# A change to a kernel

A Trainium2 kernel in Tile. Each change is traced through the code before it is run; then its result is given, and at the end why.

## The inputs

From the reference program:

~~~python
D_MODEL = 1024
BATCH = 1
SEQ = 512
DEPTH = 2
N_MIXERS = 2
N_GLA_LAYERS = (DEPTH + 1) // 2
N_SB_LAYERS = DEPTH // 2
D_FF = 2816
EPS = 1e-6
GLA_HEADS = 4
GLA_DK = D_MODEL // 2
GLA_DV = D_MODEL
GLA_HK = GLA_DK // GLA_HEADS
GLA_HV = GLA_DV // GLA_HEADS
GLA_GATE_RANK = 16
GLA_GATE_TAU = 16.0
GLA_CHUNK = 64
GLA_IN_COLS = GLA_DK + GLA_DK + GLA_DV + GLA_DV + GLA_GATE_RANK
SB_HEADS = 16
SB_HD = D_MODEL // SB_HEADS
SB_QBLOCK = 128
SB_IN_COLS = 3 * D_MODEL
kernel_name = "hybrid_gla_stickbreaking_macaron"
_drawn_inputs = setup_inputs
def setup_inputs(seed: int = 0) -> dict:
    key = jax.random.key(seed)
    ks = jax.random.split(key, 24)
    f32 = jnp.float32
    def nrm(k, shape, fan_in, gain=1.0):
        return jax.random.normal(k, shape, f32) * (gain * fan_in ** -0.5)
    def gain(k, shape):
        return 1.0 + 0.02 * jax.random.normal(k, shape, f32)
    return {
        "x": jax.random.normal(ks[0], (BATCH, SEQ, D_MODEL), f32),
        "ffn1_norm": gain(ks[1], (DEPTH, D_MODEL)),
        "ffn1_w_gate": nrm(ks[2], (DEPTH, D_MODEL, D_FF), D_MODEL),
        "ffn1_w_up": nrm(ks[3], (DEPTH, D_MODEL, D_FF), D_MODEL),
        "ffn1_w_down": nrm(ks[4], (DEPTH, D_FF, D_MODEL), D_FF),
        "mix_norm": gain(ks[5], (DEPTH, D_MODEL)),
        "ffn2_norm": gain(ks[6], (DEPTH, D_MODEL)),
        "ffn2_w_gate": nrm(ks[7], (DEPTH, D_MODEL, D_FF), D_MODEL),
        "ffn2_w_up": nrm(ks[8], (DEPTH, D_MODEL, D_FF), D_MODEL),
        "ffn2_w_down": nrm(ks[9], (DEPTH, D_FF, D_MODEL), D_FF),
        "gla_w_in": nrm(ks[10], (N_GLA_LAYERS, D_MODEL, GLA_IN_COLS), D_MODEL),
        "gla_w_gk2": nrm(ks[11], (N_GLA_LAYERS, GLA_GATE_RANK, GLA_DK), GLA_GATE_RANK),
        "gla_b_gk": 0.1 * jax.random.normal(ks[12], (N_GLA_LAYERS, GLA_DK), f32),
        "gla_o_norm": gain(ks[13], (N_GLA_LAYERS, GLA_HV)),
        "gla_w_out": nrm(ks[14], (N_GLA_LAYERS, GLA_DV, D_MODEL), GLA_DV),
        "sb_w_in": nrm(ks[15], (N_SB_LAYERS, D_MODEL, SB_IN_COLS), D_MODEL),
        "sb_w_out": nrm(ks[16], (N_SB_LAYERS, D_MODEL, D_MODEL), D_MODEL),
        "final_norm": gain(ks[17], (D_MODEL,)),
    }
def setup_inputs(seed=0):
    import zlib
    import numpy as np
    out = dict(_drawn_inputs(seed))
    spreads = {}
    factors = {'ffn1_norm': 3.835, 'ffn2_norm': 5.783, 'gla_o_norm': 15.75, 'final_norm': 8.246}
    for name, (base, spread) in spreads.items():
        noise = np.random.default_rng([zlib.crc32(name.encode()), seed]).standard_normal(out[name].shape)
        drawn = base * np.exp(spread * noise) if base else spread * noise
        out[name] = __import__('jax').numpy.asarray(drawn.astype(out[name].dtype))
    for name, factor in factors.items():
        out[name] = (out[name] * factor).astype(out[name].dtype)
    return out
~~~

## The kernel

This version passes the check below. Parts that the changes do not touch are left out, as marked.

~~~python
from contextlib import ExitStack
import numpy as np
import concourse.bass as bass
import concourse.tile as tile
from concourse import mybir
from concourse.masks import make_identity
from concourse._compat import with_exitstack
F32 = mybir.dt.float32
F32R = mybir.dt.float32r
BF16 = mybir.dt.bfloat16
U8 = mybir.dt.uint8
I32 = mybir.dt.int32
AF = mybir.ActivationFunctionType
ALU = mybir.AluOpType
PSUM = bass.MemoryType.PSUM
P = 128
T = 512
D = 1024
KD = D // P
# ... lines 20 to 26 left out
def decoder(ctx: ExitStack, tc: tile.TileContext, a: dict, out: bass.AP):
# ... lines 28 to 30 left out
    np_ = ctx.enter_context(tc.tile_pool(name="np", bufs=8))
    wp = ctx.enter_context(tc.tile_pool(name="wp", bufs=4))
    sp = ctx.enter_context(tc.tile_pool(name="sp", bufs=1))
    pp = ctx.enter_context(tc.tile_pool(name="pp", bufs=1, space=PSUM))
    banks = {"a": 2, "z": 3, "t": 2, "o": 1}
    order = "aazzztto"
    turn_ = [0]
    def psum(name, tag=None):
        if tag is None:
            tag = order[turn_[0] % 8]
            turn_[0] += 1
        return pp.tile([P, T], F32, tag=tag, bufs=banks[tag], name=name)
# ... lines 43 to 50 left out
    def two(m):
        return m.rearrange("p (h n) -> p n h", h=2)
    def four(m):
        return m.rearrange("p (h t n) -> p t n h", h=2, t=2)
    def pairs(ps):
        return ps.rearrange("p (n h) -> p n h", h=2)
    def quads(ps):
        return ps.rearrange("p (t n h) -> p t n h", t=2, h=2)
    def back_by(ps, u):
        return ps.rearrange("p (m u) -> p u m", u=u)
    def like(x, u):
        return x.rearrange("p (u m) -> p u m", u=u)
    def mm2(ps, l, r, first, last):
        mm(pairs(ps), l, two(r), first, last)
    def mm3(ps, wh, wl, mh, ml, first, last, o=pairs, m=two):
        ps, mh, ml = o(ps), m(mh), m(ml)
# ... lines 67 to 100 left out
    class Feed:
# ... lines 102 to 117 left out
        def step(self, n=1):
            while n > 0:
                if self.cur is None:
                    self.cur = self.start()
                if next(self.cur, self) is self:
                    self.cur = None
                else:
                    n -= 1
# ... lines 126 to 135 left out
    feed = Feed()
# ... lines 137 to 152 left out
    def tok(w, c0, evac, tag=None):
# ... lines 154 to 173 left out
    def back(w, r0, nf, hs, scale, nxt, late=0, tags=(None,) * 8):
# ... lines 175 to 249 left out
    def back_tok(w, r0, nf, hs, done):
# ... lines 251 to 256 left out
        def body(W):
            for i in range(NT):
                for dh in range(2):
                    ps = psum("ps_bt")
                    for f in range(nf):
                        wh, wl = W[dh * (nf // 2) + f // 2]
                        hh, hl = (quads(t)[:, i % 2, :, i // 2] for t in hs[f])
# ... lines 264 to 269 left out
    st = {}
# ... lines 271 to 278 left out
    def prep(k, gi):
        if k == 0:
            st["nh"], st["nl"] = [None] * KD, [None] * KD
        g = gT[:, gi * KD + k : gi * KD + k + 1]
        h = np_.tile([P, T], F32R, tag="xh", name="xh")
        l = np_.tile([P, T], F32R, tag="xl", name="xl")
        nc.scalar.activation(h, xs[k], AF.Copy, scale=g)
        nc.vector.scalar_tensor_tensor(
            out=l, in0=xs[k], scalar=g, in1=h.bitcast(F32), op0=ALU.mult, op1=ALU.subtract
# ... lines 288 to 290 left out
    def stats_a(tag=None):
        if st["ss"] is None:
            sums = st["sums"]
        else:
            ps = psum("ps_st", tag)
# ... lines 296 to 298 left out
        st["r4"] = rstd(sums, NT)
    def rstd(sums, n, more=None):
        v = sp.tile([P, n], F32, tag="rv", bufs=2, name="rv")
        nc.vector.tensor_scalar(
            out=v, in0=sums, scalar1=0.0 if more is None else more, scalar2=D * EPS, op0=ALU.add, op1=ALU.add
        )
        y = sp.tile([P, n], F32, tag="r4", bufs=2, name="r4")
        q = sp.tile([P, n], F32, tag="rq", bufs=2, name="rq")
        c = float(D) ** 0.5
        if n > 1:
# ... lines 309 to 311 left out
            nc.vector.tensor_scalar(
                out=y.bitcast(I32), in0=q.bitcast(I32), scalar1=-1.0, scalar2=float(0x5F3759DF), op0=ALU.mult, op1=ALU.add
            )
            for k in (1.0, 1.0, c):
                nc.vector.tensor_tensor(out=q, in0=y, in1=y, op=ALU.mult)
                nc.vector.scalar_tensor_tensor(out=q, in0=q, scalar=-0.5 * k, in1=v, op0=ALU.mult, op1=ALU.mult)
                nc.vector.scalar_tensor_tensor(out=y, in0=q, scalar=1.5 * k, in1=y, op0=ALU.add, op1=ALU.mult)
# ... lines 319 to 322 left out
        nc.vector.tensor_scalar(out=q, in0=q, scalar1=-0.5 * c, scalar2=1.5 * c, op0=ALU.mult, op1=ALU.add)
        r4 = sp.tile([P, n], F32, tag="r4", bufs=2, name="r4")
        nc.vector.tensor_tensor(out=r4, in0=y, in1=q, op=ALU.mult)
        return r4
    def stats_b(tag=None, turned=False):
        ps = psum("ps_R", tag)
        dgs = sp.tile([P, T], F32, tag="ss", name="dg")
        for i in range(NT):
            dg = dgs[:, i * P : (i + 1) * P]
            nc.vector.tensor_scalar(
                out=dg, in0=ident, scalar1=st["r4"][:, i : i + 1], scalar2=None, op0=ALU.mult
            )
            mm(ps[:, i * P : (i + 1) * P], ones, dg, True, True)
        st["R"] = sp.tile([P, T], F32, tag="sq", name="R")
        nc.vector.tensor_copy(st["R"], ps)
# ... lines 338 to 340 left out
    def two_halves(between=None, n=2):
        feed.finish()
        g = [feed.start() for _ in range(n)]
        for i in range(3):
            for x in g:
                next(x, None)
            if i == 0 and between is not None:
# ... lines 348 to 351 left out
        for evac, ps in deferred:
# ... lines 353 to 357 left out
    def act(o, i, fn, **kw):
        with tc.issue_after(st["tab"]):
            st["last"] = nc.scalar.activation(o, i, fn, **kw).ins
    class FFN:
# ... lines 362 to 364 left out
        def __init__(self, wg, wu, wd, gi, nxt, first=False, last=False):
            self.gi, self.normed, self.first = gi, False, first
            self.evac_g_, self.evac_u_ = self.evac_g, lambda ps: self.evac_u(ps, 0)
            if first:
                self.NORMED = 8
            self.defer, self.gates = [], []
            self.lead = []
            self.hs = [[] for _ in self.GROUPS]
# ... lines 373 to 375 left out
            for group, (c0, c1) in enumerate(self.GROUPS):
                slots, put = 2 * (c1 - c0), 0
                for i in range(slots):
                    c, f = c0 + i // 2, i % 2
                    if f == 0:
                        g, u = Chunk(cols(wg, c * 256, 256), KD, 256), Chunk(cols(wu, c * 256, 256), KD, 256)
                    d = self.defer if i == 0 and c == 0 else None
                    f_ = f
                    if first and c == 0:
                        g, u = (Chunk(cols(w, f * P, P), KD, P) for w in (wg, wu))
# ... lines 386 to 390 left out
                    elif c not in self.SEVEN_UP:
                        feat(g, f_, self.evac_g, defer=self.defer if first and i == 1 else d, o=quads, m=four)
                    elif f == 0:
                        feat(g, 0, self.evac_g, o=quads, m=four), feat(g, 1, self.evac_g, o=quads, m=four)
                    if c not in self.SEVEN_UP:
                        feat(u, f_, lambda ps, h=group: self.evac_u(ps, h), defer=d, o=quads, m=four)
# ... lines 397 to 407 left out
                n = 2 * (c1 - c0)
                end = group + 1 == len(self.GROUPS)
                downs = [(wd, c0 * 256, n, self.hs[group], part, nxt if end else None) for part in range(n)]
            self.count = len(feed.q) - base
            if last:
                back_tok(wd, c0 * 256, n, self.hs[group], nxt)
# ... lines 414 to 417 left out
        def seven(self, ch, group=None):
            H = T // 2
            s12, v = [None], {}
            def sums_12(t):
                s = s12[0] = self.tp.tile([P, KD, P], F32, tag="s", bufs=4, name="s12")
                nc.vector.tensor_tensor(out=s[:, 0:4], in0=t[:, 0:4, P:], in1=t[:, 4:8, P:], op=ALU.add)
                nc.vector.tensor_tensor(out=s[:, 4:8], in0=s[:, 0:4], in1=t[:, 0:4, 0:P], op=ALU.subtract)
                return s
            def sums_34(t):
                s = self.tp.tile([P, KD, P], F32, tag="s", bufs=4, name="s34")
                nc.vector.tensor_tensor(out=s[:, 0:4], in0=t[:, 0:4, 0:P], in1=t[:, 0:4, P:], op=ALU.subtract)
                nc.vector.tensor_tensor(out=s[:, 4:8], in0=t[:, 4:8, 0:P], in1=s12[0][:, 4:8], op=ALU.subtract)
                return s
            def prod(o, w, w0, b, first=True):
                for j in range(4):
                    bh, bl = b(j)
                    wh, wl = w[0][:, w0 + j], w[1][:, w0 + j]
                    for n, (l_, r_) in enumerate(((wh, bh), (wl, bh), (wh, bl))):
                        nc.tensor.matmul(
                            pairs(o), l_, r_, start=first and j + n == 0, stop=j == 3 and n == 2, skip_group_check=True
# ... lines 438 to 442 left out
            def add(o, x, y):
                nc.vector.tensor_tensor(out=o, in0=x, in1=y, op=ALU.add)
            def left(o, w):
                if group is None:
# ... lines 447 to 449 left out
            def rest(o, c):
                if group is None:
                    st["silu"] = nc.scalar.activation(o[:, c:T], o[:, c:T], AF.Silu).ins
                    self.gates.append(o)
# ... lines 454 to 456 left out
            def body_1(W):
                ax, s = W
                v["w"], v["z"], v["q"] = psum("ps_w"), psum("ps_z"), psum("ps_q")
# ... lines 460 to 463 left out
                nc.scalar.copy(v["u2"], w)
                yield
                prod(z, s, 4, lambda j: self.t_half(1, j))
                add(v["u2"], z, v["u2"])
                yield
                prod(q, s, 0, lambda j: self.t_half(0, j))
                v["c5"] = part("c5")
                nc.scalar.copy(v["c5"], q)
                yield
                prod(w, ax, 4, half(4, 0), first=False)
                left(v["o"], w)
                yield
            def body_2(W):
# ... lines 477 to 481 left out
                add(u3, y, v["u2"])
                nc.vector.tensor_tensor(out=o1[:, H:T], in0=u3, in1=v["c5"], op=ALU.add)
                yield
                prod(q, s, 4, half(4, 1), first=False)
                add(o0[:, H:T], q, v["u2"])
                rest(o0, H)
                yield
                o = v["w"][:, H:T]
                prod(o, a22, 0, lambda j: self.t_half(3, j))
                add(o1[:, 0:H], o, u3)
                rest(o1, 0)
                yield
            feed.q.append(Entry([(ch, lambda t: t[:, :, 0:P], KD, P), (ch, sums_12, KD, P)], body_1))
            feed.q.append(Entry([(ch, sums_34, KD, P), (ch, lambda t: t[:, 4:8, P:], 4, P)], body_2))
        def t_half(self, i, j):
            h, l = self.ts[2 * j + i // 2]
            c = slice(i % 2 * 256, i % 2 * 256 + 256)
            return two(h[:, c]), two(l[:, c])
        def scaled(self, k):
            t = self.tp.tile([P, T], F32, tag="t", name="xn")
            g = gT[:, self.gi * KD + k : self.gi * KD + k + 1]
            nc.vector.scalar_tensor_tensor(
                out=t, in0=xs[k], scalar=g, in1=st["R"], op0=ALU.mult, op1=ALU.mult
            )
            return t
        def cut(self, h, l, t):
            nc.scalar.copy(h, t)
            nc.vector.tensor_tensor(out=l, in0=t, in1=h.bitcast(F32), op=ALU.subtract)
            return h, l
        def normed_input(self):
            self.n, self.ts = [None] * KD, [None] * KD
            H = T // 2
            def sub(o, p, q):
                nc.vector.tensor_tensor(out=o, in0=p, in1=q, op=ALU.subtract)
            def piece(j):
                x, y = self.scaled(j), self.scaled(j + 4)
                for k, t in ((j, x), (j + 4, y)):
                    h = self.hp.tile([P, T], F32R, tag="nh", bufs=8, name="nh")
                    l = self.hp.tile([P, T], F32R, tag="nl", bufs=8, name="nl")
# ... lines 521 to 531 left out
        def sums(self):
# ... lines 533 to 536 left out
            return [lambda i=i: piece(i) for i in range(KD)]
        def evac_g(self, ps):
# ... lines 539 to 542 left out
            self.gates.append(t)
# ... lines 544 to 549 left out
        def close(self, t, group):
            h = self.hp.tile([P, T], F32R, tag="hh", name="hh")
            l = self.hp.tile([P, T], F32R, tag="hl", name="hl")
            self.hs[group].append(self.cut(h, l, t))
        def run(self, between=None):
            with tc.tile_pool(name="hp", bufs=8, reuse_waits="tile") as self.hp, tc.tile_pool(
                name="tp", bufs=5, reuse_waits="tile"
            ) as self.tp:
                st["few"] = self.hp
                new_norm()
                if self.first:
                    with tc.manual_schedule():
                        feed.entries(1)
                        stats_b(turned=True)
                        flush(self.defer)
                else:
                    two_halves(stats_a)
                    stats_b(turned=True)
                    flush(self.defer)
# ... lines 569 to 578 left out
                if between is not None:
# ... lines 580 to 584 left out
    class GLA:
        def __init__(self, w_in, w_gk2, b_gk, og, w_out, nxt):
            self.w_in, self.w_gk2, self.b_gk, self.og = w_in, w_gk2, b_gk, og
            self.defer = []
            self.q, self.k, self.b, self.v = [None] * 4, [None] * 4, [None] * 4, []
            self.gn, self.on, self.hs = [None] * KD, [None] * KD, []
            chunks = [Chunk(cols(w_in, c * 256, 256), KD, 256) for c in range(4)]
            def qk(h):
                feat(chunks[h // 2], h % 2, lambda ps: self.evac_q(h, ps), "a", self.defer if h < 2 else None)
            def kk(h):
                feat(chunks[2 + h // 2], h % 2, lambda ps: self.evac_k(h, ps), "a" if h else "z")
            qk(0), qk(1), kk(0), kk(1), qk(2), qk(3), kk(2), kk(3)
            for c in range(4):
                tok(w_in, 1024 + c * 256, lambda i, ps, c=c: self.evac_v(c, i, ps), "a")
                ch = Chunk(cols(w_in, 2048 + c * 256, 256), KD, 256)
                for f in range(2):
                    feat(ch, f, lambda ps, j=2 * c + f: self.evac_g(j, ps), "a")
            back(w_out, 0, KD, self.hs, 1.0, nxt, late=2, tags=("a", "a", "z", "z", "z", "t", "t", "o"))
        def page(self, name):
            return self.qp.tile([P, T], F32, tag="q", name=name)
        def evac_q(self, h, ps):
            self.q[h] = self.page("q")
            nc.vector.scalar_tensor_tensor(
                out=like(self.q[h], 2),
                in0=back_by(ps, 2),
                scalar=float(P) ** -0.5,
                in1=like(st["R"], 2),
# ... lines 612 to 614 left out
        def evac_k(self, h, ps):
            self.k[h] = self.page("k")
            nc.vector.tensor_tensor(
                out=like(self.k[h], 2), in0=back_by(ps, 2), in1=like(st["R"], 2), op=ALU.mult
            )
        def evac_v(self, c, i, ps):
            nc.scalar.activation(
                like(self.v[i][:, c * 256 : c * 256 + 256], 2),
                back_by(ps, 2),
                AF.Copy,
                scale=st["r4"][:, i : i + 1],
            )
        def evac_g(self, j, ps):
            self.gn[j] = self.gp.tile([P, T], F32, tag="g", name="gn")
            nc.vector.tensor_tensor(
                out=like(self.gn[j], 2), in0=back_by(ps, 2), in1=like(st["R"], 2), op=ALU.mult
# ... lines 631 to 633 left out
            nc.scalar.activation(t, g, AF.Abs)
            act(t, t, AF.Exp, scale=-1.0)
            act(t, t, AF.Ln, bias=1.0)
            nc.vector.scalar_tensor_tensor(out=t, in0=g, scalar=0.0, in1=t, op0=ALU.min, op1=ALU.subtract)
            act(t, t, AF.Exp)
            nc.vector.tensor_tensor(out=g, in0=g, in1=t, op=ALU.mult)
        def gate_weights(self):
            def fold(x, y):
                nc.vector.tensor_tensor(out=x, in0=x, in1=y, op=ALU.add)
            gr = self.ep.tile([P, KD, 16], F32, tag="e", name="gr")
# ... lines 644 to 646 left out
            for u in range(2):
# ... lines 648 to 650 left out
                nc.scalar.copy(gs[:, :, 0:16], r)
                nc.vector.tensor_tensor(
                    out=gs[:, :, 32:48], in0=r, in1=gs[:, :, 0:16].bitcast(F32), op=ALU.subtract
# ... lines 654 to 660 left out
            self.w2 = [self.gp.tile([P, T], F32R, tag="g", name="w2" + t) for t in "hl"]
            nc.scalar.copy(self.w2[0], w2)
            nc.vector.tensor_tensor(
                out=self.w2[1][0:64], in0=w2[0:64], in1=self.w2[0][0:64].bitcast(F32), op=ALU.subtract
# ... lines 665 to 676 left out
            nc.vector.tensor_tensor(out=ey[:, 0:64], in0=ident[:, 0:64], in1=ident[:, 64:P], op=ALU.add)
            self.eye = self.ep.tile([P, 32], F32, tag="eye", bufs=1, name="eye")
            nc.vector.tensor_tensor(out=self.eye, in0=ey[:, 0:32], in1=ey[:, 32:64], op=ALU.add)
# ... lines 680 to 682 left out
        def gate_low(self):
            self.psg = psum("ps_gk", "z")
            for k in range(KD):
                mm(self.psg, self.gs[k], st["h"][k], k == 0, False)
                mm(self.psg, self.gs[k], st["l"][k], False, k == KD - 1)
        def gate_logits(self):
            g, ga, (wh, wl) = self.gf, self.ga, self.w2
            nc.vector.tensor_tensor(out=g[0:48], in0=self.psg[0:48], in1=st["R"][0:48], op=ALU.mult)
            nc.scalar.copy(ga[0:48], g[0:48])
            nc.vector.tensor_tensor(out=ga[64:112], in0=g[0:48], in1=ga[0:48].bitcast(F32), op=ALU.subtract)
            self.la = []
            for i in range(NT):
                ps = psum("ps_z", "z")
                s = slice(i * P, (i + 1) * P)
# ... lines 697 to 699 left out
                nc.scalar.activation(t, ps, AF.Abs)
                act(t, t, AF.Exp, scale=-1.0)
                act(t, t, AF.Ln, bias=1.0)
                nc.vector.scalar_tensor_tensor(
                    out=t, in0=ps, scalar=0.0, in1=t, op0=ALU.min, op1=ALU.subtract
                )
                self.la.append(t)
        def decay(self, h):
            ps = psum("ps_d", "t")
# ... lines 709 to 712 left out
        def levels(self, h):
            q, k, b = self.q[h], self.k[h], self.b[h]
            S = self.S[h] = self.Ss[h % 2]
            def prepare(B):
                def halves(t):
                    r = t.rearrange("p (n two c) -> p n two c", two=2, c=B)
# ... lines 719 to 721 left out
                ref = b0[:, :, B - 1 : B].to_broadcast([P, T // (2 * B), B])
                nc.vector.tensor_tensor(out=e0, in0=ref, in1=b0, op=ALU.subtract)
                nc.vector.tensor_tensor(out=e1, in0=b1, in1=ref, op=ALU.subtract)
                act(e, e, AF.Exp)
# ... lines 726 to 728 left out
            es = []
            for B in LEVELS:
                es.append(prepare(B))
                yield
            yield
            coarse, fine = psum("ps_S", "z"), psum("ps_C", "z")
            def tile_(ps, c0, j, l, r):
                n = 1
                for d in r.shape[1:]:
                    n *= d
                o = ps[j * 32 : j * 32 + 32, c0 : c0 + n]
                if len(r.shape) == 3:
                    o = o.rearrange("p (m c) -> p m c", c=r.shape[2])
                nc.tensor.matmul(o, l, r, start=True, stop=True, skip_group_check=True)
            with tc.manual_schedule(engines={mybir.EngineType.PE}):
                for i in range(NT):
                    c = i * P
                    for j, (li, m, n) in enumerate(((0, 64, 64), (0, 64, 64), (1, 96, 32))):
                        tile_(coarse, (0, 0, T // 2)[j] + i * n, j, es[li][:, c + j * 32 : c + j * 32 + 32], es[li][:, c + m : c + m + n])
                    tile_(coarse, T // 2 + i * 32, 0, es[1][:, c : c + 32], es[1][:, c + 32 : c + 64])
                for i in range(NT):
                    for j in range(NT):
                        c = slice(i * P + j * 32, i * P + j * 32 + 32)
                        tile_(fine, i * 32, j, k[:, c], q[:, c])
                for n, B in enumerate(FINE):
                    for i in range(NT):
                        for j in range(NT):
                            c = slice(i * P + j * 32, i * P + j * 32 + 32)
                            e = es[n + 2][:, c]
                            r = e.rearrange("p (m two c) -> p m two c", two=2, c=B)[:, :, 1, :]
                            tile_(fine, P + n * 64 + i * 16, j, e, r)
            C = self.hp.tile([P, NT, 32], F32, tag="C", bufs=1, name="C")
            nc.vector.tensor_tensor(
                out=C,
                in0=fine[:, 0:P].rearrange("p (n c) -> p n c", n=NT),
                in1=self.eye.unsqueeze(1).to_broadcast([P, NT, 32]),
                op=ALU.mult,
            )
            for n, B in enumerate(FINE):
                nc.vector.copy_predicated(
                    out=C.rearrange("p n (m two c) -> p n m two c", two=2, c=B)[:, :, :, 1, :],
                    mask=self.lvl[:, n * 16 : n * 16 + 16]
                    .rearrange("p (m c) -> p m c", c=B)
                    .unsqueeze(1)
                    .to_broadcast([P, NT, 16 // B, B]),
                    data=fine[:, P + n * 64 : P + n * 64 + 64].rearrange("p (n m c) -> p n m c", n=NT, c=B),
                )
            nc.scalar.copy(S[0:64, :, 64:P], coarse[0:64, 0 : T // 2].rearrange("p (n c) -> p n c", n=NT))
            for m in (0, 64):
                nc.scalar.copy(
# ... lines 779 to 781 left out
            for j in range(NT):
                s = slice(j * 32, j * 32 + 32)
                nc.vector.tensor_copy(S[s, :, s], C[s])
        def output(self, h):
            q, k, b, v, S = self.q[h], self.k[h], self.b[h], self.v, self.S[h]
            hp, ep = self.hp, self.ep
# ... lines 788 to 790 left out
            nc.vector.tensor_tensor(
                out=kd[:, 0:n3].rearrange("p (n s) -> p n s", n=3),
                in0=bl[:, 0:3].to_broadcast([P, 3, P]),
                in1=b[:, 0:n3].rearrange("p (n s) -> p n s", n=3),
                op=ALU.subtract,
            )
            act(kd[:, 0:n3], kd[:, 0:n3], AF.Exp)
            nc.vector.tensor_tensor(out=kd[:, 0:n3], in0=kd[:, 0:n3], in1=k[:, 0:n3], op=ALU.mult)
            eb = hp.tile([P, T], F32, tag="eb", name="eb")
            act(eb, b, AF.Exp)
            el = hp.tile([P, NT], F32, tag="el", name="el")
            act(el, bl.rearrange("p n o -> p (n o)"), AF.Exp)
            nc.vector.tensor_tensor(out=eb, in0=eb, in1=q, op=ALU.mult)
            yield
            ps = psum("ps_kd", "o")
            for i in range(3):
                s = slice(i * P, (i + 1) * P)
                nc.tensor.transpose(ps[:, s], kd[:, s], ident)
            kt = hp.tile([P, n3], F32, tag="kt", name="kt")
            nc.scalar.copy(kt, ps[:, 0:n3])
            yield
            sts = []
            for i in range(3):
                ps = psum("ps_s", "o")
                mm(ps[:, 0:256], kt[:, i * P : (i + 1) * P], v[i][:, h * 256 : h * 256 + 256], True, True)
                s = hp.tile([P, 256], F32, tag="st", bufs=6, name="st")
                if i == 0:
                    nc.vector.tensor_copy(s, ps[:, 0:256])
                else:
                    nc.vector.scalar_tensor_tensor(
                        out=s, in0=sts[-1], scalar=el[:, i : i + 1], in1=ps[:, 0:256], op0=ALU.mult, op1=ALU.add
                    )
                sts.append(s)
                yield
            po = []
            for vb in range(2):
                ps = psum("ps_o", "t")
                c0 = h * 256 + vb * P
                for i in range(NT):
                    s = slice(i * P, (i + 1) * P)
                    mm(ps[:, s], v[i][:, c0 : c0 + P], S[:, i], True, i == 0)
                    if i > 0:
                        mm(ps[:, s], sts[i - 1][:, vb * P : (vb + 1) * P], eb[:, s], False, True)
                po.append(ps)
# ... lines 835 to 838 left out
                else:
                    nc.vector.tensor_tensor(out=sq, in0=sq, in1=t, op=ALU.add)
                yield
            sh, sl = (ep.tile([P, T], F32R, tag="e", name="s" + t) for t in "hl")
            nc.scalar.copy(sh, sq)
            nc.vector.tensor_tensor(out=sl, in0=sq, in1=sh.bitcast(F32), op=ALU.subtract)
            yield
            ps = psum("ps_on", "o")
# ... lines 847 to 849 left out
            nc.vector.tensor_scalar(
                out=vv, in0=ps, scalar1=1.0 / 256, scalar2=EPS, op0=ALU.mult, op1=ALU.add
            )
            y = ep.tile([P, T], F32, tag="y", bufs=2, name="y")
            act(y, vv, AF.Ln)
            act(y, y, AF.Exp, scale=-0.5)
# ... lines 856 to 858 left out
            nc.vector.tensor_scalar(out=vv, in0=vv, scalar1=-0.5, scalar2=1.5, op0=ALU.mult, op1=ALU.add)
            nc.vector.tensor_tensor(out=y, in0=y, in1=vv, op=ALU.mult)
            for vb in range(2):
                j = h * 2 + vb
                t = self.page("on")
                nc.vector.scalar_tensor_tensor(
                    out=t, in0=po[vb], scalar=self.og[:, vb : vb + 1], in1=y, op0=ALU.mult, op1=ALU.mult
                )
                self.on[j] = t
            yield
        def close(self, h):
            for j in (2 * h, 2 * h + 1):
                nc.vector.tensor_tensor(out=self.on[j], in0=self.on[j], in1=self.gn[j], op=ALU.mult)
                hh = self.gp.tile([P, T], F32R, tag="g", name="oh")
                hl = self.qp.tile([P, T], F32R, tag="q", name="ol")
                nc.scalar.copy(hh, self.on[j])
                nc.vector.tensor_tensor(out=hl, in0=self.on[j], in1=hh.bitcast(F32), op=ALU.subtract)
                self.hs.append((hh, hl))
        def run(self):
            with ExitStack() as es:
                self.qp = es.enter_context(tc.tile_pool(name="qp", bufs=12, reuse_waits="tile"))
                self.gp = es.enter_context(tc.tile_pool(name="gp", bufs=8, reuse_waits="tile"))
                vp = es.enter_context(tc.tile_pool(name="vp", bufs=1, reuse_waits="tile"))
                self.hp = es.enter_context(tc.tile_pool(name="hp2", bufs=2, reuse_waits="tile"))
                self.ep = es.enter_context(tc.tile_pool(name="ep", bufs=4, reuse_waits="tile"))
                self.v = [vp.tile([P, D], F32, name=f"v{i}") for i in range(NT)]
                self.S = [None] * 4
                self.Ss = [vp.tile([P, NT, P], F32, name=f"S{i}") for i in range(2)]
                for S in self.Ss:
                    nc.gpsimd.memset(S, 0.0)
                new_norm()
                exp_ln_tables(st["silu"])
                self.gate_weights()
                self.one = vp.tile([P, P], F32R, name="one")
                nc.gpsimd.memset(self.one.bitcast(F32), 1.0)
                two_halves()
                stats_a("t")
                self.gate_low()
                feed.step(1)
                stats_b("t")
                flush(self.defer)
                feed.step(1)
                self.gate_logits()
                feed.entries(1)
                self.decay(0)
                self.decay(1)
                prev = None
                for h in range(4):
                    if h == 1:
                        self.decay(2)
                        self.decay(3)
                    for n, _ in enumerate(self.levels(h)):
                        feed.step(1)
                        if prev is not None and n >= 1:
                            next(prev, None)
                            if n == 4:
                                feed.step(1)
                    if prev is not None:
                        for n, _ in enumerate(prev):
                            if h < 3 or n == 0:
                                feed.step(1)
                        self.close(h - 1)
                    prev = self.output(h)
                while feed.pos < self.end:
                    feed.step(1)
                feed.finish()
                for n, _ in enumerate(prev):
                    if n < 6:
                        feed.step(1)
                self.close(3)
# ... lines 929 to 939 stand in the diff
                    ch = Chunk(cols(w_in, o + p * P, P), KD, P)
# ... lines 941 to 1008 stand in the diff
                        data1=l[:, c][:, ::-1],
                        initial=0.0,
# ... lines 1011 to 1024 stand in the diff
                    for i in range(j, NT):
                        yb, yc = self.BK[i]
                        nc.tensor.transpose(ps[:, c0 : c0 + P], ys[yb][:, yc + j * P : yc + (j + 1) * P], ident)
                        c0 += P
                t = self.hp.tile([P, w], F32, tag=f"w{bk}", name="wt")
                act(t, ps[:, 0:w], AF.Exp)
# ... lines 1031 to 1037 stand in the diff
                for e in range(2):
                    c = (2 * p + e) * 64
                    nc.tensor.matmul(
                        po[e * 64 : e * 64 + 64, j * P : T],
                        self.v[j][:, c : c + 64],
                        self.wt[p, e][bk][:, c0 : c0 + n],
                        start=j == 0,
                        stop=j == 3,
                    )
            h = self.op.tile([P, T], F32R, tag="oh", name="oh")
            l = self.op.tile([P, T], F32R, tag="ol", name="ol")
            nc.scalar.copy(h, po)
            nc.vector.tensor_tensor(out=l, in0=po, in1=h.bitcast(F32), op=ALU.subtract)
            self.hs.append((h, l))
        def run(self):
# ... lines 1053 to 1059 stand in the diff
                self.idb = vp.tile([P, P], BF16, name="idb")
                self.negm = vp.tile([P, P], BF16, name="negm")
                nc.vector.tensor_copy(self.idb, ident)
                nc.gpsimd.dma_start(self.negm, a["c_neg"])
                new_norm()
                exp_ln_tables(st["silu"])
                two_halves()
                stats_a("t")
                feed.step(2)
# ... lines 1069 to 1094 stand in the diff
    def ffn(n, i, gi, nxt, **kw):
        phases.append(FFN(a[f"ffn{n}_w_gate"][i], a[f"ffn{n}_w_up"][i], a[f"ffn{n}_w_down"][i], gi, nxt, **kw))
    xt = {}
    def to_tokens(tp):
        st["tp"] = tp
        fin = st["fin"] = tp.tile([P, D], F32, tag="s", bufs=4, name="fin")
        nc.gpsimd.dma_start(fin, a["final_norm"].partition_broadcast(P))
        for hf in range(2):
            ps = [psum("ps_T") for _ in range(NT)]
            for m in range(4):
                for i in range(NT):
                    nc.tensor.transpose(
                        ps[i][:, m * P : (m + 1) * P], xs[hf * 4 + m][:, i * P : (i + 1) * P], ident
                    )
            for i in range(NT):
                xt[i, hf] = xs[hf * 4 + i]
                nc.scalar.copy(xt[i, hf], ps[i])
    def last(dh, i, ps):
        x = xt[i, dh]
        nc.vector.scalar_tensor_tensor(
            out=like(x, 2), in0=back_by(ps, 2), scalar=0.5, in1=like(x, 2), op0=ALU.mult, op1=ALU.add
        )
        fin = st["fin"]
        sq = st["sq"][:, 2 * i + dh : 2 * i + dh + 1]
        nc.scalar.activation(ps, x, AF.Square, accum_out=sq)
        rows = out[0, i * P : (i + 1) * P]
        if dh == 0:
            st["xf"] = st["tp"].tile([P, T], F32, tag="s", bufs=4, name="xf")
            nc.vector.tensor_tensor(out=st["xf"], in0=x, in1=fin[:, 0:T], op=ALU.mult)
            return
        r = rstd(sq, 1, st["sq"][:, 2 * i : 2 * i + 1])
        nc.vector.scalar_tensor_tensor(out=x, in0=x, scalar=r, in1=fin[:, T:D], op0=ALU.mult, op1=ALU.mult)
        nc.sync.dma_start(rows[:, T:D], x)
        nc.scalar.activation(st["xf"], st["xf"], AF.Copy, scale=r)
        nc.scalar.dma_start(rows[:, 0:T], st["xf"])
    ffn(1, 0, 0, lambda k: prep(k, 2), first=True)
    phases.append(
        GLA(a["gla_w_in"][0], a["gla_w_gk2"][0], a["gla_b_gk"], gT[:, 48:50], a["gla_w_out"][0], lambda k: prep(k, 4))
    )
    phases[-1].end = len(feed.q) - 2
    ffn(2, 0, 4, lambda k: prep(k, 1))
    ffn(1, 1, 1, lambda k: prep(k, 3))
    phases.append(SB(a["sb_w_in"][0], a["sb_w_out"][0], lambda k: prep(k, 5)))
    phases[-1].end = len(feed.q) - 2
    ffn(2, 1, 5, last, last=True)
    with tc.tile_pool(name="ip", bufs=1) as ip, tc.manual_schedule():
        f1 = phases[0]
        lead = f1.lead
        x0, raws = {}, []
        gls = [ip.tile([P, P], F32, name=f"gl{n}") for n in range(2)]
        def rows_of(hf):
            for i in range(NT):
                x0[i, hf] = ip.tile([P, T], F32, name=f"x0_{i}_{hf}")
                nc.sync.dma_start(x0[i, hf], a["x"][0, i * P : (i + 1) * P, hf * T : (hf + 1) * T])
        def first_weights(hf):
            s = slice(hf * 4, hf * 4 + 4)
            for c in lead[:2]:
                if hf == 0:
                    c.t = ip.tile([P, KD, P], F32, tag="raw0", bufs=4, name="raw0")
                nc.sync.dma_start(c.t[:, s], c.src[:, s])
        def gains(n, names):
            row = n * 16
            for nm in names:
                r = a[nm].rearrange("l (k p) -> (l k) p", p=P)
                nc.scalar.dma_start(gls[n][row : row + r.shape[0]], r)
                row += r.shape[0]
# ... lines 1161 to 1174 left out
        W = []
        for _ in range(2):
            W.append(tuple(wp.tile([P, KD, P], F32R, tag="w" + t, bufs=4, name="w" + t) for t in "hl"))
        px = [psum("ps_x", t) for t in "aazz"]
        pg, pu = psum("ps_f", "z"), None
        idle = psum("ps_i", "o")
        sums = [ip.tile([P, NT], F32, name=f"sums{hf}") for hf in range(2)]
        nh, nl = [], []
        def fill(n):
            for _ in range(n):
# ... lines 1185 to 1193 left out
        def high(k):
            nh.append(np_.tile([P, T], F32R, tag="xh", name="xh"))
            nc.scalar.activation(nh[k], px[k], AF.Copy, scale=gT[:, k : k + 1])
        def low(k):
            nl.append(np_.tile([P, T], F32R, tag="xl", name="xl"))
            nc.vector.scalar_tensor_tensor(
                out=nl[k], in0=px[k], scalar=gT[:, k : k + 1], in1=nh[k].bitcast(F32), op0=ALU.mult, op1=ALU.subtract
            )
        def w_high(n, hf):
            s = slice(hf * 4, hf * 4 + 4)
            nc.scalar.copy(W[n][0][:, s], lead[n].t[:, s])
        def w_low(n, hf):
            s = slice(hf * 4, hf * 4 + 4)
            nc.vector.tensor_tensor(
                out=W[n][1][:, s], in0=lead[n].t[:, s], in1=W[n][0][:, s].bitcast(F32), op=ALU.subtract
            )
        def keep(*ks):
            for k in ks:
                if k % 4 < 2:
                    nc.scalar.copy(xs[k], px[k])
                else:
                    nc.vector.tensor_copy(xs[k], px[k])
        def prod(n, k):
            mm3((pg, pu)[n], W[n][0][:, k], W[n][1][:, k], nh[k], nl[k], k == 0, k == KD - 1, quads, four)
# ... lines 1218 to 1220 left out
        ps = psum("ps_g", "t")
# ... lines 1222 to 1235 left out
        px += [psum("ps_x", t) for t in "tt"]
# ... lines 1237 to 1246 left out
        pu = psum("ps_f", "o")
# ... lines 1248 to 1251 left out
        px += [psum("ps_x", t) for t in "aa"]
# ... lines 1253 to 1258 left out
        for k in range(4, KD):
# ... lines 1260 to 1262 left out
        for k in range(4, KD):
            prod(1, k)
        f1.defer += [(f1.evac_g_, pg), (f1.evac_u_, pu)]
# ... lines 1266 to 1268 left out
        ps = psum("ps_g", "z")
# ... lines 1270 to 1272 left out
        st["sums"] = sp.tile([P, NT], F32, tag="rq", bufs=2, name="sums")
        nc.vector.tensor_tensor(out=st["sums"], in0=sums[0], in1=sums[1], op=ALU.add)
# ... lines 1275 to 1277 left out
        feed.pos = 2
# ... lines 1279 to 1296 left out
def kernel(**inputs):
# ... lines 1298 to 1303 left out
    for name, v in host.items():
        arrays[f"in_{name}_dram"] = v
        args[name] = nc.dram_tensor(
            f"in_{name}_dram", v.shape, mybir.dt.from_np(v.dtype), kind="ExternalInput"
# ... lines 1308 to 1313 left out
~~~

## The check

Each version is built for the chip and then run in the instruction-level simulator with its race detector on. The run must end, and the outputs must be finite and agree with the reference within bounds. A version can fail by a data race, a semaphore race, a deadlock, NaN or inf, wrong values, a read of memory that it has not written, or a refusal by the build. The simulator fills memory that was never written with NaN and refuses most reads of bytes that still belong to an earlier tile. Tile gives a tile its slot at its first write; tiles of one tag take their slots in the order in which the code first writes them, while other ready work may be reordered; a deadlock over slots is found when the kernel is built. The race detector takes semaphore waits and drains, with what follows from them, as order. Queue order serves between TensorE's matmuls and transposes, except in the row-tile case below; on another engine it does not order a compute instruction's write after an earlier compute instruction's read, whatever the distance. It also counts as data races, when nothing orders them, two engines on one PSUM bank and 32-partition quadrant, reads included; two matmuls from different row tiles of one tiling mode into one bank and quadrant; and two Pool instructions in which different Q7 cores both read or both write the same 16 partitions, the cores being counted from each operand's start partition. A wait on an engine's compute instruction covers its earlier compute instructions. Most reads of SBUF or PSUM bytes last written under another tensor's name are refused, padding included.

## Change 1, to the kernel above

~~~diff
--- before.py
+++ after.py
@@ -929,11 +929,12 @@
                 feed.entries(self.end + 2 - feed.pos)
                 turn_[0] = 0
     class SB:
-        BK = {3: (0, 0), 2: (1, 0), 1: (2, 0), 0: (2, 256)}
-        WID = (512, 384, 384)
+        BK = {3: (0, 0), 2: (1, 0), 0: (1, 384), 1: (2, 0)}
+        WID = (512, 512, 256)
         TW = (512, 512, 256)
+        FEED = ((1, 1, 2, 1, 1),) + ((1, 1, 1, 1, 1),) * 5 + ((1, 1, 1, 1, 0), (1, 1, 1, 1, 1))
         def __init__(self, w_in, w_out, nxt):
-            self.defer, self.qk, self.hs = [], {}, []
+            self.defer, self.q, self.k, self.hs = [], {}, {}, []
             def pair(p):
                 d = self.defer if p == 0 else None
                 for o, evac in ((0, self.evac_q), (D, self.evac_k)):
@@ -941,68 +942,85 @@
                     feat(ch, 0, lambda ps, evac=evac: evac(p, ps), "a", d)
             def vals(c):
                 tok(w_in, 2 * D + c * 256, lambda i, ps: self.evac_v(c, i, ps), "z" if c == 0 else "a")
-            pair(0), vals(0), pair(1), pair(2), vals(1), pair(3), pair(4), vals(2)
-            pair(5), pair(6), vals(3), pair(7)
-            back(w_out, 0, KD, self.hs, 1.0, nxt, late=2, tags=("a", "a", "z", "z", "z", "t", "t", "o"))
+            pair(0), vals(0), pair(1), pair(2), vals(1), pair(3), pair(4), pair(5), vals(2)
+            pair(6), pair(7), vals(3)
+            back(w_out, 0, KD, self.hs, 1.0, nxt, late=2, tags=("a", "z", "z", "z", "t", "t", "o", "a"))
         def evac_v(self, c, i, ps):
-            nc.scalar.activation(
-                like(self.v[i][:, c * 256 : c * 256 + 256], 2),
-                back_by(ps, 2),
-                AF.Copy,
-                scale=st["r4"][:, i : i + 1],
-            )
+            nc.vector.tensor_scalar(
+                out=like(self.v[i][:, c * 256 : c * 256 + 256], 2),
+                in0=back_by(ps, 2),
+                scalar1=st["r4"][:, i : i + 1],
+                scalar2=None,
+                op0=ALU.mult,
+            )
+        def parts(self, t, tag):
+            h, l = (self.qp.tile([P, T], F32R, tag=tag + x, name=tag + x) for x in "hl")
+            nc.scalar.copy(h, t)
+            nc.vector.tensor_tensor(out=l, in0=t, in1=h.bitcast(F32), op=ALU.subtract)
+            return h, l
         def evac_q(self, p, ps):
-            t = self.qp.tile([P, T], F32, tag="n", bufs=2, name="n")
+            t = self.qp.tile([P, T], F32, tag="n", name="n")
             nc.vector.scalar_tensor_tensor(
                 out=like(t, 2), in0=back_by(ps, 2), scalar=0.125, in1=like(st["R"], 2), op0=ALU.mult, op1=ALU.mult
             )
-            for e in range(2):
-                own, oth = slice(e * 64, e * 64 + 64), slice(64 - e * 64, 128 - e * 64)
-                m = self.qp.tile([P, T], F32R, tag="mq", name="mq")
-                nc.scalar.copy(m[own], t[own])
-                nc.vector.tensor_tensor(out=m[oth], in0=t[own], in1=m[own].bitcast(F32), op=ALU.subtract)
-                self.qk[p, e, "q"] = m
+            self.q[p] = self.parts(t, "q")
         def evac_k(self, p, ps):
-            t = self.qp.tile([P, T], F32, tag="n", bufs=2, name="n")
-            nc.vector.tensor_tensor(out=like(t, 2), in0=back_by(ps, 2), in1=like(st["R"], 2), op=ALU.mult)
-            for e in range(2):
-                own, oth = slice(e * 64, e * 64 + 64), slice(64 - e * 64, 128 - e * 64)
-                m = self.qp.tile([P, T], F32R, tag="kh", name="kh")
-                l = self.qp.tile([P, T], F32R, tag="kl", name="kl")
-                nc.scalar.copy(m[own], t[own])
-                nc.vector.tensor_copy(m[oth], t[own])
-                nc.vector.tensor_tensor(out=l[own], in0=t[own], in1=m[own].bitcast(F32), op=ALU.subtract)
-                nc.vector.tensor_copy(l[oth], l[own].bitcast(F32))
-                self.qk[p, e, "k"] = (m, l)
-        def weights_log(self, p, e):
-            m = self.qk[p, e, "q"]
-            kh, kl = self.qk[p, e, "k"]
-            self.ys[p, e] = ys = [None] * 3
-            for bk, tiles in ((1, (2,)), (2, (1, 0)), (0, (3,))):
-                ps = psum("ps_z", "z")
-                w = self.WID[bk]
-                def add(o_, l_, r_, first, last=False):
-                    nc.tensor.matmul(o_, l_, r_, start=first, stop=last, skip_group_check=True)
-                for n_, i in enumerate(tiles):
-                    c0, n = self.BK[i][1], max(2, i + 1) * P
-                    ts_ = slice(i * P, (i + 1) * P)
-                    add(ps[:, c0 : c0 + n], m[:, ts_], kh[:, 0:n], n_ == 0)
-                    add(ps[:, c0 : c0 + n], m[:, ts_], kl[:, 0:n], False)
-                m0 = P if bk == 2 else w - P
-                nb = (w - m0) // P
-                add(
-                    ps[:, m0:w].rearrange("p (n s) -> p n s", n=nb),
-                    self.idb,
-                    self.negm.unsqueeze(1).to_broadcast([P, nb, P]),
-                    False,
-                    True,
-                )
-                r = self.hp.tile([P, w], F32, tag=f"r{bk}", name="r")
-                l = self.hp.tile([P, w], F32, tag=f"l{bk}", bufs=1, name="l")
-                nc.scalar.activation(l, ps[:, 0:w], AF.Softplus)
-                nc.vector.memset(r, 0.0)
-                for i in tiles:
-                    c = slice(self.BK[i][1], self.BK[i][1] + (i + 1) * P)
+            t = self.qp.tile([P, T], F32, tag="n", name="n")
+            nc.vector.tensor_tensor(
+                out=t.rearrange("p (e h m) -> p e h m", e=2, h=2),
+                in0=ps.rearrange("p (m e h) -> p e h m", e=2, h=2),
+                in1=st["R"].rearrange("p (h m e) -> p e h m", h=2, e=2),
+                op=ALU.mult,
+            )
+            self.k[p] = self.parts(t, "k")
+        def logits(self, p):
+            (qh, ql), (kh, kl) = self.q[p], self.k[p]
+            a, b = [psum("ps_z", "z") for _ in range(2)], [psum("ps_z", t) for t in "zt"]
+            c = psum("ps_z", "t")
+            self.banks = [(a[e], b[e], c[:, e * 256 : e * 256 + 256]) for e in range(2)]
+            def add(o, l, r, first=False):
+                nc.tensor.matmul(o, l, r, start=first, stop=False, skip_group_check=True)
+            with tc.manual_schedule(engines={mybir.EngineType.PE}):
+                for n, both in enumerate(
+                    (
+                        ((0, 1, c, 0, True), (1, 0, b[1], 384, True)),
+                        ((0, 3, a[0], 0, True), (1, 3, a[1], 0, True)),
+                        ((0, 2, b[0], 0, True), (1, 2, b[1], 0, False)),
+                        ((0, 0, b[0], 384, False), (1, 1, c, 256, False)),
+                    )
+                ):
+                    for n_, (x, y) in enumerate(((qh, kh), (ql, kh), (qh, kl))):
+                        for e, i, ps, c0, first in both:
+                            r, w = slice(e * 64, e * 64 + 64), (i + 1) * P
+                            add(
+                                pairs(ps[:, c0 : c0 + w]),
+                                x[r, i * P : i * P + P],
+                                two(y[r])[:, 0 : w // 2],
+                                first and n_ == 0,
+                            )
+                    if n == 0:
+                        nc.scalar.copy(c[:, 256:257], c[:, 0:1])
+                diag = [t[:, 384:512].rearrange("p (n s) -> p n s", n=1) for t in a]
+                diag += [t[:, 256:512].rearrange("p (n s) -> p n s", n=2) for t in b]
+                diag.append(c.rearrange("p (n two s) -> p n two s", two=2, s=P)[:, :, 1])
+                for o in diag:
+                    add(o, self.idb, self.negm.unsqueeze(1).to_broadcast([P, o.shape[1], P]))
+        def chain(self, p, e, bk):
+            if bk == 0:
+                self.ys[p, e] = [None] * 3
+            ps, w = self.banks[e][bk], self.WID[bk]
+            r = self.hp.tile([P, w], F32, tag=f"r{bk}", name="r")
+            l = self.hp.tile([P, w], F32, tag=f"l{bk}", bufs=1, name="l")
+            nc.scalar.activation(l, ps[:, 0:w], AF.Abs)
+            act(l, l, AF.Exp, scale=-1.0)
+            act(l, l, AF.Ln, bias=1.0)
+            if bk == 2:
+                nc.vector.tensor_scalar(out=r, in0=ps[:, 0:w], scalar1=0.0, scalar2=None, op0=ALU.max)
+            else:
+                nc.scalar.activation(r, ps[:, 0:w], AF.Relu)
+            for i, (b, c0) in self.BK.items():
+                if b == bk:
+                    c = slice(c0, c0 + (i + 1) * P)
                     nc.vector.tensor_tensor_scan(
                         out=l[:, c][:, ::-1],
                         data0=r[:, c][:, ::-1],
@@ -1011,14 +1029,13 @@
                         op0=ALU.add,
                         op1=ALU.add,
                     )
-                nc.vector.tensor_tensor(out=r, in0=ps[:, 0:w], in1=l, op=ALU.subtract)
-                ys[bk] = r
-                yield
+            nc.vector.tensor_tensor(out=r, in0=ps[:, 0:w], in1=l, op=ALU.subtract)
+            self.ys[p, e][bk] = r
         def weights(self, p, e):
             ys = self.ys.pop((p, e))
             self.wt[p, e] = wt = []
             for bk, blocks in ((0, (0,)), (1, (1, 3)), (2, (2,))):
-                ps = psum("ps_T", "t")
+                ps = psum("ps_T", "o")
                 w = self.TW[bk]
                 c0 = 0
                 for j in blocks:
@@ -1031,7 +1048,7 @@
                 wt.append(t)
                 yield
         def values(self, p):
-            po = psum("ps_oT", "o")
+            po = psum("ps_oT", "a")
             for j in range(NT):
                 bk, c0 = ((0, 0), (1, 0), (2, 0), (1, 384))[j]
                 n = T - j * P
@@ -1053,7 +1070,7 @@
             with ExitStack() as es:
                 vp = es.enter_context(tc.tile_pool(name="vp2", bufs=1, reuse_waits="tile"))
                 self.op = es.enter_context(tc.tile_pool(name="op", bufs=8, reuse_waits="tile"))
-                self.qp = es.enter_context(tc.tile_pool(name="qp2", bufs=4, reuse_waits="tile"))
+                self.qp = es.enter_context(tc.tile_pool(name="qp2", bufs=2, reuse_waits="tile"))
                 self.hp = es.enter_context(tc.tile_pool(name="hp3", bufs=2, reuse_waits="tile"))
                 self.v = [vp.tile([P, D], F32, name=f"w{i}") for i in range(NT)]
                 self.ys, self.wt = {}, {}
@@ -1069,26 +1086,32 @@
                 stats_b("t")
                 flush(self.defer)
                 feed.step(4)
-                steps = [3] * 12 + [2, 1, 1, 2, 2]
-                for s in range(17):
-                    p, e = divmod(s, 2)
-                    q, f = divmod(s - 1, 2)
-                    n = steps[s]
-                    if s < 16:
-                        for i, _ in enumerate(self.weights_log(p, e)):
-                            if i == 1:
-                                feed.step(1)
-                                n -= 1
-                    if s > 0:
-                        for i, _ in enumerate(self.weights(q, f)):
-                            if i < 2 and n > 0:
-                                feed.step(1)
-                                n -= 1
-                        feed.step(n)
-                        if f == 1:
-                            self.values(q)
-                    else:
-                        feed.step(n)
+                ahead = None
+                for p, n in enumerate(self.FEED + ((1, 1, 1),)):
+                    last_ = p == len(self.FEED)
+                    if not last_:
+                        self.logits(p)
+                        own = iter([(e, bk) for e in range(2) for bk in range(3)])
+                    for g in range(3):
+                        if not last_:
+                            for e, bk in [next(own) for _ in range((1, 1, 2)[g])]:
+                                self.chain(p, e, bk)
+                        if ahead is not None:
+                            next(ahead)
+                        feed.step(n[g])
+                    if not last_:
+                        self.chain(p, *next(own))
+                    if p > 0:
+                        self.values(p - 1)
+                    if last_:
+                        break
+                    self.chain(p, *next(own))
+                    own = self.weights(p, 0)
+                    for g in range(3):
+                        next(own)
+                        if g < 2:
+                            feed.step(n[3 + g])
+                    ahead = self.weights(p, 1)
                 feed.entries(self.end + 2 - feed.pos)
                 turn_[0] = 0
     phases = []
~~~

### Trace

1. Hunks in order.
- `BK`, `WID`, `FEED`: query tile 0 moves to bank 1 column 384; the widths become 512, 512, 256.
- Feed order: `pair(5)` goes before `vals(2)`, `pair(7)` before `vals(3)`. The `back` tags become a,z,z,z,t,t,o,a.
- `evac_v` moves to VectorE. `parts` gives tags qh, ql, kh, kl. `evac_k` stores a permuted K.
- `logits` fills five PSUM tiles (3 z, 2 t) by 64-row matmuls. `chain` replaces Softplus and uses r0-r2 and l0-l2.
- `weights` moves from t to o, `values` from o to a. `qp2` gets 2 buffers. The run loop is rewritten.

2. K layout. `feat` by default leaves token h*256+n at PSUM column 2n+h. `evac_k` reads ps column 4m+2e+h, that is token h*256+2m+e. R is read at h*256+2m+e, the same token. The value goes to t at e*256+h*128+m. In `logits`, `two(y[r])` offers y[h'*256+n'] for output column 2n'+h'. With h'=e and n'=h*128+m that is column h*256+2m+e, the token itself. `[:, 0 : w // 2]` keeps tokens 0 to w-1. Q uses `like`/`back_by` and stays in natural order.

3. Written bits.
- c: the head 0, tile 1 matmul starts at columns 0:256 and clears the bank's bits. Head 1 later writes 256:512 with start False, finds clear bits and overwrites.
- b[1]: tile 0 starts at 384:512; tile 2 at 0:384 does not start and overwrites.
- b[0]: tile 2 starts, tile 0 does not.
- a[e]: one tile each.
- Only `n_ == 0` can start, so the ql and kl products add. No second start hits an open group.

4. Does the one-column copy spoil the sum in c? `nc.scalar.copy(c[:, 256:257], c[:, 0:1])` writes column 256, but a ScalarE write sets no bits (the Trainium skill's PSUM page). The bit is still clear from head 0's start, so head 1's first product overwrites it. The source column 0 has already been written by all three products.

5. Row tiles. Partitions 0:64 and 64:128 are different row tiles, for which queue order is not enough. a[0] and b[0] get only row tile 0, a[1] and b[1] only row tile 64. c gets both: row 0 at n=0, row 64 at n=3. Between them, the copy reads column 0, so it waits on the row-0 matmuls. The row-64 matmul writes over column 256, so it waits on the copy. That chain PE to ACT to PE orders the two tiles. `manual_schedule` names only the PE, and the tracked dependencies supply the waits. The mask matmuls take K=128, another tiling mode. In the next pair, a t bank may pass from row tile 64 to row tile 0, but only after the chain's ACT and DVE reads release it.

6. Masks. a: 384:512 is tile 3's diagonal. b: 256:384 is tile 2's and 384:512 tile 0's. c: `[:, :, 1]` gives 128:256 and 384:512, tile 1 of each head. All bits there are set, so the masks add. No matmul carries stop=True; the skill says `last_mm` has no observable effect, and `skip_group_check=True` stands on each. A builder check on this cannot be excluded from the text.

7. Operands. 64-partition operands start at 0 or 64, with both matmul operands on the same rows. The smallest moving size is 128 columns. `evac_v` and the `max` each take one PSUM tensor, which VectorE permits. Whether float32r meets a special restriction on row tiles the Trainium skill does not say.

8. Chain arithmetic. l = ln(1+exp(-|z|)) and r = max(z,0), so the scan adds r+l, which is softplus(z). Masked entries give 0+0. Then r = z - sum, as before. All of r and l is written before the scan. The scans cover bank 0: 512; bank 1: 384+128; bank 2: 256, so `l` is wholly cumulative at the subtraction. The c bank is read by ACT (Abs) and DVE (max, subtract); they are accesses of one tile, which Tile serializes by bank.

9. Loop calls. `own` yields (0,0); (0,1); (0,2),(1,0); then (1,1); then (1,2): six chains before the next `logits` replaces `self.banks`. `weights(p,0)` makes three trips after them, and `weights(p,1)` three in the next pass, before `values(p)`. In the last pass three `next(ahead)` precede `values(7)`.

10. Can r0 deadlock? It has two slots. In pass p+1, `chain(p+1,1,0)` writes r0 before the third `next(ahead)`, whose block j=2 still reads r0 of (p,1) through BK[3]. The Relu must therefore wait for transposes coded later. These need r0 and r1 of (p,1), already written, and the o bank, freed by trip two's Exp. That Exp does not follow the Relu. w2's older tile was read by `values(p-1)`. Nothing the transposes need depends on the blocked Relu, and ready work may be reordered, so no cycle forms. r1 and r2 of head 1 are written after that trip.

11. Weight tiles w0-w2: (p,0) and (p,1) live until `values(p)`, and `weights(p+1,0)` comes after it. Two buffers suffice.

12. Feed counts. The `feat` and `tok` bodies are left out. Two steps per `feat` and four per `tok` are inferred: `step(2)` and `step(4)` finish `vals(0)` and leave 2. The order then ends at pair1 4, pair2 8, vals1 12, pair3 16, pair4 20, pair5 24, vals2 28, pair6 32, pair7 36, vals3 40. Before `logits(1..7)` the steps are 8, 13, 18, 23, 28, 33, 37, against needs 4, 8, 16, 20, 24, 32, 36: met. `values(6)` comes after step 40, exactly `vals(3)`'s end. This holds if the evacuation precedes its counted yield, as in the printed `body_1`; the lines are not shown.

13. q and k slots. Before `logits(1)` pairs 1 and 2 are live; before `logits(3)` pair 3 and q of 4; before `logits(4)` pair 4 and q of 5. At most two are live per tag, so no needed tile is displaced.

14. PSUM slots. `logits` takes all z and t, and every chain of the previous pair was coded earlier. `values` takes one a while an unfinished `feat` holds at most the other. Five `back` steps remain before `values(7)`; by tag they take a,z,z,z,t at most, if one tile a step. That leaves one a for `values(7)` and o for the last transposes.

15. Space: qp2 goes from 28 KiB (2 n and 12 others of 2 KiB) to 20 KiB. r stays at 1280 columns in two buffers, l likewise. No growth.

16. Weighing. No certain fault appears. The riskiest new access is the second row tile into c, closed by `nc.scalar.copy(c[:, 256:257], c[:, 0:1])` standing between the two. The remaining doubts, in order, are `values(6)` at exactly step 40, float32r on 64 rows, and the missing stop. The forecast is a pass.

Verdict before the run: it passes the check (chance of passing: 79 in 100).

### Result

The version passed the check. It also gave the right result on a Trainium2 chip.

## Why change 1 passed

A near version failed with a data race:

~~~text
PsumBankConflict: PSUM bank conflict (core 0): PE WRITE(ps_z_13535) and the earlier PE WRITE(ps_z_13535) both use PSUM bank 7, partitions 0-31, and nothing orders them: the earlier instruction is PE instruction #8411 and engine PE is only synchronized with PE instructions through #8370. PSUM collision: two Tensor Engine matmuls from different row tiles (stationary operands at SBUF partitions 0 and 64, tiling mode 64x128) write the same PSUM bank quadrant (partitions 0-127 and 0-127) without ordering. The PE array runs different row tiles of one tiling mode concurrently; on trn2 this is NRT error 1004 (PSUM_COLLISION) at 4 or more fp32 columns per matmul and silently wrong sums at 1-2 columns [cut]
~~~

From that version to this one:

~~~diff
--- before.py
+++ after.py
@@ -982,26 +982,28 @@
                 nc.tensor.matmul(o, l, r, start=first, stop=False, skip_group_check=True)
             with tc.manual_schedule(engines={mybir.EngineType.PE}):
-                for both in (
-                    ((0, 3, a[0], 0, True), (1, 3, a[1], 0, True)),
-                    ((0, 2, b[0], 0, True), (1, 2, b[1], 0, True)),
-                    ((0, 1, c, 0, True), (1, 0, b[1], 384, False)),
-                    ((0, 0, b[0], 384, False), (1, 1, c, 256, False)),
+                for n, both in enumerate(
+                    (
+                        ((0, 1, c, 0, True), (1, 0, b[1], 384, True)),
+                        ((0, 3, a[0], 0, True), (1, 3, a[1], 0, True)),
+                        ((0, 2, b[0], 0, True), (1, 2, b[1], 0, False)),
+                        ((0, 0, b[0], 384, False), (1, 1, c, 256, False)),
+                    )
                 ):
                     for n_, (x, y) in enumerate(((qh, kh), (ql, kh), (qh, kl))):
                         for e, i, ps, c0, first in both:
-                            r, n = slice(e * 64, e * 64 + 64), (i + 1) * P
+                            r, w = slice(e * 64, e * 64 + 64), (i + 1) * P
                             add(
-                                pairs(ps[:, c0 : c0 + n]),
+                                pairs(ps[:, c0 : c0 + w]),
                                 x[r, i * P : i * P + P],
-                                two(y[r])[:, 0 : n // 2],
+                                two(y[r])[:, 0 : w // 2],
                                 first and n_ == 0,
                             )
+                    if n == 0:
+                        nc.scalar.copy(c[:, 256:257], c[:, 0:1])
                 diag = [t[:, 384:512].rearrange("p (n s) -> p n s", n=1) for t in a]
                 diag += [t[:, 256:512].rearrange("p (n s) -> p n s", n=2) for t in b]
                 diag.append(c.rearrange("p (n two s) -> p n two s", two=2, s=P)[:, :, 1])
-                for both in ((0, 1), (4, 3), (1, 0), (2, 4), (3, 2)):
-                    for g, d in enumerate(both):
-                        r, o = slice(g * 64, g * 64 + 64), diag[d]
-                        add(o, self.idb[r], self.negm[r].unsqueeze(1).to_broadcast([64, o.shape[1], P]))
+                for o in diag:
+                    add(o, self.idb, self.negm.unsqueeze(1).to_broadcast([P, o.shape[1], P]))
         def chain(self, p, e, bk):
             if bk == 0:
~~~

It most easily breaks in PSUM tile `c`, where head 0's tile 1 has its stationary operand on partitions 0:64 and head 1's on 64:128. These are different row tiles writing one bank, and queue order does not serve there; the check states this and the message repeats it.

In the near version `(0, 1, c, 0, True)` and `(1, 1, c, 256, False)` stood in adjacent groups with nothing between them. Its masks were also cut into 64-row halves, so row 0 and row 64 both wrote `c` and other banks again. The message names only `ps_z_13535`; the product pair on `c` is likely, being first in issue order.

Here the row-0 group comes first and `nc.scalar.copy(c[:, 256:257], c[:, 0:1])` follows. The copy reads what row 0 wrote, and the later row-64 product overwrites column 256, so Tile orders PE, ScalarE, PE. By the Trainium skill's PSUM page a ScalarE write sets no bits, so the first row-64 product overwrites the copied value. Moving `b[1]`'s start to tile 0 keeps its groups right. `add(o, self.idb, ...)` masks with all 128 rows, so no mask pair in one bank comes from two row tiles.

The trace in hindsight. The forecast was right. Step 5 decided it: it found the two row tiles in `c` and the PE, ScalarE, PE chain; step 4 showed that the copy harms no sum. One phrase is false, in step 15: "in two buffers, l likewise"; `l` also totals 1280 columns, but stands at `bufs=1`. The other counts hold: 8, 13, 18, 23, 28, 33, 37 steps, 40 at `values(6)`, and 28 to 20 KiB. The pass settles the doubts about the missing stop, float32r on 64 rows, the `r0` slots and `values(6)`. Step 12 rested on the left-out bodies of `feat` and `tok`, step 14 on one tile a step, and step 2's default column order on left-out lines.

To carry over. When matmuls of one tiling mode from stationary operands at partitions 0 and 64 write one PSUM bank and quadrant, look for an instruction on another engine that depends on the first and that the second must wait for, or for an explicit drain between them. Check too that a copy added for this leaves the `has_written` bits and the sum intact.
